# A change to a kernel

A Trainium2 kernel in Tile. Each change is traced through the code before it is run; then its result is given, and at the end why.

## The inputs

From the reference program:

~~~python
D_MODEL = 1024
BATCH = 1
SEQ = 256
DEPTH = 2
GRID_W = 64
CTX_LEN = 256
EPS = 1e-6
N_DIR = 2
D_CONV = D_MODEL // 4
D_MLSTM = D_MODEL // 2
D_LRU = D_MODEL // 4
D_MIX = D_CONV + D_MLSTM + D_LRU
CONV_WIDTH = 31
MLSTM_HEADS = 4
MLSTM_HD = D_MLSTM // MLSTM_HEADS
MLSTM_CHUNK = 128
LRU_HEADS = 4
LRU_BW = D_LRU // LRU_HEADS
LRU_CONV_WIDTH = 4
LRU_C = 8.0
SPLITS = (D_CONV, D_CONV, D_MLSTM, D_MLSTM, D_MLSTM, D_MLSTM,
          N_DIR * MLSTM_HEADS, N_DIR * MLSTM_HEADS, D_LRU, D_LRU)
IN_COLS = sum(SPLITS)
N_GROUPS = 4
EXPERTS_PER_GROUP = 4
N_EXPERTS = N_GROUPS * EXPERTS_PER_GROUP
TOP_K = 2
D_EXPERT = 512
kernel_name = 'hybrid_conv_mlstm_rglru_hmoe_dit'
~~~

The reference program's inputs, by name, type and shape:

~~~text
x: float32 [1, 256, 1024]
c: float32 [1, 1024]
ctx: float32 [1, 256, 1024]
c_ctx: float32 [1024]
w_mod: float32 [2, 1024, 6144]
b_mod: float32 [2, 6144]
norm1_g: float32 [2, 1024]
norm2_g: float32 [2, 1024]
w_in: float32 [2, 1024, 3088]
conv_w: float32 [2, 31, 256]
conv_b: float32 [2, 256]
conv_ln_g: float32 [2, 256]
conv_ln_b: float32 [2, 256]
mlstm_b_i: float32 [2, 2, 4]
mlstm_b_f: float32 [2, 2, 4]
mlstm_norm_g: float32 [2, 512]
lru_conv_w: float32 [2, 2, 4, 256]
lru_conv_b: float32 [2, 2, 256]
lru_w_a: float32 [2, 2, 4, 64, 64]
lru_b_a: float32 [2, 2, 256]
lru_w_x: float32 [2, 2, 4, 64, 64]
lru_b_x: float32 [2, 2, 256]
lru_lambda: float32 [2, 2, 256]
w_out: float32 [2, 1024, 1024]
w_rg: float32 [2, 1024, 4]
b_rg: float32 [2, 4]
w_re: float32 [2, 1024, 16]
b_re: float32 [2, 16]
w_gate: float32 [2, 16, 1024, 512]
w_up: float32 [2, 16, 1024, 512]
w_down: float32 [2, 16, 512, 1024]
final_g: float32 [1024]
~~~

## The kernel

This version passes the check below. Parts that the changes do not touch are left out, as marked.

~~~python
from contextlib import ExitStack
import concourse.bass as bass
import concourse.tile as tile
from concourse import mybir
from concourse._compat import with_exitstack
F32 = mybir.dt.float32
F32R = mybir.dt.float32r
I32 = mybir.dt.int32
AF = mybir.ActivationFunctionType
OP = mybir.AluOpType
AX = mybir.AxisListType
P = 128
D = 1024
KC = 8
NE = 16
EPS = 1e-6
BIG = 1e30
DH = 128
NTAP = 31
C_IDENT, C_MB0, C_MB1, C_TRI0, C_TRI1, C_STRICT, C_IOTA = [128 * i for i in range(7)]
C_MISC = 128 * 7
NCONST = C_MISC + 32
RING = 7
OVER = 3
NPE = 1
BP = (2, 3)
ENGS = [mybir.EngineType.PE, mybir.EngineType.Activation, mybir.EngineType.DVE]
RING2 = (2, 4)
START = {mybir.EngineType.Activation, mybir.EngineType.DVE, mybir.EngineType.Pool, mybir.EngineType.SP}
LOE = ((0, 1), (0, 1), (0, 1), (0, 1))
ORDER = [4 * g + j for j in range(4) for g in (0, 2, 1, 3)]
@with_exitstack
def hybrid_kernel(ctx, tc, x, c, cx, c_ctx, w_mod, b_mod, norm1_g, norm2_g, w_in, conv_w, conv_b, conv_ln_g,
# ... lines 34 to 37 left out
    V, S, G, T = nc.vector, nc.scalar, nc.gpsimd, nc.tensor
    keep = ctx.enter_context(tc.tile_pool(name="keep", bufs=1))
    ring = ctx.enter_context(tc.tile_pool(name="ring", bufs=RING))
    dram = ctx.enter_context(tc.tile_pool(name="dram", bufs=1, space=bass.MemoryType.DRAM))
    box = {}
    def show(name, ap):
        if dbg is not None and name in dbg:
            nc.sync.dma_start(dbg[name], ap)
    Yd = dram.tile([NE - NPE, P, D], F32, name="Yd", tag="Yd")
    cnt = [0]
    def bank(shape=(P, 512)):
        cnt[0] += 1
        return box["ps"].tile(list(shape), F32, tag="ps", name=f"ps{cnt[0]}", bufs=box["nps"])
    def kt(shape, dt=F32, name=None, tag=None, bufs=1):
        return keep.tile(list(shape), dt, name=name, tag=tag or name, bufs=bufs)
# ... lines 53 to 64 left out
    def halves(a):
        return a[0].rearrange("(i p) d -> p i d", p=P)
    def hload(a, name, tag, pool=None):
        t = (pool or keep).tile([P, 2, D], F32, name=name, tag=tag, bufs=1)
        nc.sync.dma_start(t, halves(a))
        return t
    def pair(tag, name, dt=F32):
        return [kt([P, 4, 512], dt, name=f"{name}{h}", tag=f"{tag}{h}") for h in "ab"]
# ... lines 73 to 75 left out
    def rows(a, s, **kw):
        return a.rearrange(s, **kw)
# ... lines 78 to 91 left out
    def load_rows(gi, eng):
        rt = box["rows"][:, gi]
        o = 0
        for name, ap in groups[gi]:
            n = ap.shape[0]
            eng.dma_start(rt[o:o + n, :], ap)
            col[name] = (gi, o, n)
            o += n
        rts.append((rt, o))
    def columns(gi):
        rt, o = rts[gi]
        pc = kt([P, o], name=f"pc{gi}")
        ps = bank()
        T.transpose(ps[:, :o], rt[:o, :], ident[:o, :o])
        V.tensor_copy(pc, ps[:, :o])
        for name, _ in groups[gi]:
            _, o0, n = col[name]
            col[name] = pc[:, o0:o0 + n]
    cS = kt([P, KC, 32], name="cS")
    V.memset(cS, 0.0)
    cwh = kt([P, 2 * NTAP * 2], name="cwh")
# ... lines 113 to 115 left out
    def first_columns():
        columns(0)
        S.activation(cS[:, :, 0], col["c"], AF.Silu)
        S.activation(cS[:, :, 1], col["cc"], AF.Silu)
    def other_columns():
        for gi in (2, 3):
            columns(gi)
        V.tensor_scalar(cwh, col["cw"], 0.5, None, op0=OP.mult)
        for name, t in halfs.items():
            V.tensor_scalar(t, col[name], 0.5, None, op0=OP.mult)
        lam = col["lam"]
        lsp = kt([P, 8], name="lsp")
        lt = kt([P, 8], name="lt")
        V.tensor_scalar(lt, lam, -1.0, 0.0, op0=OP.mult, op1=OP.max)
        V.scalar_tensor_tensor(lsp, lam, -1.0, lam, op0=OP.mult, op1=OP.min)
        S.activation(lsp, lsp, AF.Exp)
        S.activation(lsp, lsp, AF.Ln, bias=onec)
        V.tensor_tensor(lsp, lsp, lt, op=OP.add)
        V.tensor_scalar(scol, lsp, -4.0, None, op0=OP.mult)
        V.tensor_scalar(snh, lsp, 2.0, None, op0=OP.mult)
    bif, brt = [], []
    def load_biases():
        for l in range(2):
            t = kt([P, 16], name=f"bif{l}")
            nc.gpsimd.dma_start(t[:, 0:8], mlstm_b_i[l].rearrange("d h -> (d h)").partition_broadcast(P))
            nc.gpsimd.dma_start(t[:, 8:16], mlstm_b_f[l].rearrange("d h -> (d h)").partition_broadcast(P))
            bif.append(t)
            t = kt([P, 20], name=f"brt{l}")
            nc.gpsimd.dma_start(t[:, 0:4], b_rg[l].partition_broadcast(P))
            nc.gpsimd.dma_start(t[:, 4:20], b_re[l].partition_broadcast(P))
            brt.append(t)
    modc = [kt([P, 48, 2], name=f"modc{l}") for l in range(2)]
    s1 = [kt([P, KC, 2], name=f"s1_{l}") for l in range(2)]
    s2 = [kt([P, KC, 2], name=f"s2_{l}") for l in range(2)]
    wn = [0]
    def wtile(src, shape, pool=None):
        wn[0] += 1
        t = (pool or ring).tile(list(shape), F32, tag="w", name=f"w{wn[0]}")
        nc.sync.dma_start(t, src)
        return t
    def split(eng, hi, lo, raw):
        S.copy(hi, raw)
        eng.tensor_tensor(lo, raw, hi.bitcast(F32), op=OP.subtract)
    def wpair(w, a, lo=None):
        raw = wcols(w, a)
        wn[0] += 1
        return raw, *[(lo if p == "l" and lo is not None else None) or
                      ring.tile([P, KC, 256], F32R, tag="w", name=f"w{wn[0]}{p}") for p in "hl"]
    def whalf(raw, hi, lo, hf):
        sl = slice(4 * hf, 4 * hf + 4)
        split((V, G)[hf], hi[:, sl], lo[:, sl], raw[:, sl])
    def wsplit(w, a):
        r = wpair(w, a)
        for hf in range(2):
            whalf(*r, hf)
        return r[1:]
    def wcols(w, a, n=256):
        return wtile(w[:, a:a + n].rearrange("(k p) f -> p k f", p=P), [P, KC, n])
    def mod_ld(l, q):
        return [wcols(w_mod[l], q * 512 + hf * 256) for hf in range(2)]
    def mod_mm(l, q, tmp, ws=None):
        ps = bank()
        for hf in range(2):
            w = ws[hf] if ws else wcols(w_mod[l], q * 512 + hf * 256)
            for k in range(KC):
                j = k % 4
                T.matmul(ps[32 * j:32 * j + 32, hf * 256:hf * 256 + 256], cS[:, k, :], w[:, k, :],
                         start=(k < 4), stop=(k >= 4))
        mp = tmp.tile([P, 512], F32, tag="t2", name=f"mp{l}_{q}")
        S.copy(mp, ps)
        return mp
    def mod_fin(l, q, mp):
        ps2 = bank([P, 4, P])
        for f in range(4):
            T.transpose(ps2[:, f, :], mp[:, f * P:f * P + P], ident)
        mc = modc[l][:, 4 * q:4 * q + 4, :]
        V.tensor_reduce(mc, ps2.rearrange("p f (j m) -> p f m j", m=32)[:, :, 0:2, :], axis=AX.X, op=OP.add)
        b = col[f"bm{l}"][:, 4 * q:4 * q + 4]
        V.tensor_tensor(mc, mc, b.unsqueeze(2).to_broadcast([P, 4, 2]), op=OP.add)
    def mod_pair(l, q, tmp):
        mod_fin(l, q, mod_mm(l, q, tmp))
    def mod_scale(dst, l, ch, g, a=0, b=KC):
        for m in range(2):
            V.scalar_tensor_tensor(dst[l][:, a:b, m], modc[l][:, 8 * ch + a:8 * ch + b, m], 1.0,
                                   col[g][:, 8 * l + a:8 * l + b], op0=OP.add, op1=OP.mult)
    def gate_rows(l, ch, pool, tag, ms, bufs=1):
        g = {}
        for m in ms:
            t = pool.tile([P, D], F32, tag=tag, name=f"gr{l}_{ch}_{m}", bufs=bufs)
            for hf in range(2):
                ps = bank()
                for f in range(4):
                    k = 8 * ch + 4 * hf + f
                    T.transpose(ps[:, f * P:f * P + P], modc[l][:, k, m:m + 1].to_broadcast([P, P]), ident)
                S.copy(t[:, hf * 512:hf * 512 + 512], ps)
            g[m] = t
        return g
    def rstd_of(h, ss, junk, sq=None):
        if sq is None:
            for i in range(2):
                S.activation(junk[i], h[:, i, :], AF.Square, accum_out=ss[:, 0, i:i + 1])
        else:
            V.tensor_reduce(ss[:, 0, :], sq, axis=AX.X, op=OP.add)
        V.tensor_scalar(ss[:, 1, :], ss[:, 0, :], 1.0 / D, EPS, op0=OP.mult, op1=OP.add)
        G.tensor_tensor(ss[:, 2, :], ss[:, 1, :], mhalf[:, 0:2], op=OP.pow)
        return ss[:, 2]
    def norm_nat(h, xs, r):
        for i in range(2):
            V.tensor_scalar(xs[i], h[i], r[:, i:i + 1], None, op0=OP.mult)
        return xs
    def norm_t(xs, kp):
        ps = bank([P, 2, 2, P])
        for kk in range(2):
            k = 2 * kp + kk
            for i in range(2):
                T.transpose(ps[:, kk, i, :], xs[i][:, k * P:k * P + P], ident)
        return ps
    def norm_ev(ps, kp, m, l, sc, ch, dst, lo, c0, perm, tmp, tag="t2", eng=None, both=None):
        k2 = slice(2 * (kp % 2), 2 * (kp % 2) + 2)
        d = dst[kp // 2][:, k2, c0:c0 + 256]
        if lo is not None:
            cnt[0] += 1
            raw = tmp.tile([P, 2, 256], F32, tag, f"un{cnt[0]}")
# ... lines 239 to 241 left out
        def put(eng, t, kk):
            k = 2 * kp + kk
            o = t[:, kk].rearrange("p (w r) -> p r w", r=4) if perm else t[:, kk]
            if eng is S:
                S.activation(o, srcs[kk], AF.Identity, bias=modc[l][:, 8 * ch + k, m:m + 1],
                             scale=sc[l][:, k, m:m + 1])
            else:
                V.tensor_scalar(o, srcs[kk], sc[l][:, k, m:m + 1], modc[l][:, 8 * ch + k, m:m + 1],
                                op0=OP.mult, op1=OP.add)
# ... lines 251 to 257 left out
        else:
            both.append(([lambda kk=kk: put((S, V)[m], d, kk) for kk in range(2)],
                         [lambda kk=kk: put((V, S)[m], raw, kk) for kk in range(2)],
                         lambda: (eng or V).tensor_tensor(lo[kp // 2][:, k2, c0:c0 + 256], raw, d.bitcast(F32),
                                                          op=OP.subtract)))
            return
        if lo is not None:
            (eng or V).tensor_tensor(lo[kp // 2][:, k2, c0:c0 + 256], raw, d.bitcast(F32), op=OP.subtract)
    def norm_T(xs, m, l, sc, ch, dst, lo, c0, perm, tmp):
        for kp in range(4):
            norm_ev(norm_t(xs, kp), kp, m, l, sc, ch, dst, lo, c0, perm, tmp, eng=(V, G)[LOE[kp][m]])
    def thin0(ps, w, srcs, n, ks, last=True, first=True):
        for si, src in enumerate(srcs):
            for k in ks:
                j = k % 4
                T.matmul(ps[32 * j:32 * j + 32, :n], w[:, k, :], src[k // 4][:, k % 4, :n],
                         start=(first and si == 0 and k < 4), stop=(last and si == len(srcs) - 1 and k >= 4))
    def thin1(w, srcs, nt, tmp, name, ps=None):
        n = nt * P
        if ps is None:
            ps = bank()
            thin0(ps, w, srcs, n, range(KC))
        sb = tmp.tile([P, 512], F32, tag="t2", name=f"{name}s")
        S.copy(sb[:, :n], ps[:, :n])
        return sb
    def thin2(sb, nt):
        ps2 = bank([P, 4, P])
        for i in range(nt):
            T.transpose(ps2[:, i, :], sb[:, i * P:i * P + P], ident)
        return ps2.rearrange("p i (j m) -> p i m j", m=32)[:, 0:nt]
    def mixer(l, hs, fill):
        last = l == 1
        nseq = 1 if last else 2
        NO = 256 * nseq
        nto = 2 * nseq
        with tc.tile_pool(name=f"mx{l}", bufs=1, reuse_waits="tile") as mx, \
                tc.tile_pool(name=f"mp{l}", bufs=1, space=bass.MemoryType.PSUM, reuse_waits="tile") as mps:
            box["ps"], box["nps"] = mps, 8
            NB = {"t2": 4, "t4": 4, "q4": 6, "sm": 4}
            class tmp:
                @staticmethod
                def tile(shape, dt, tag, name, bufs=None):
                    return mx.tile(list(shape), dt, tag=tag, name=name, bufs=bufs or NB[tag])
            def t4(name, shape):
                return tmp.tile(shape, F32, "t4", f"{name}{l}")
            def q4(name, shape):
                return tmp.tile(shape, F32, "q4", f"{name}{l}")
            def t2(name, shape=(P, 512)):
                return tmp.tile(shape, F32, "t2", f"{name}{l}")
            def sm(name, shape, dt=F32, tag=None):
                return mx.tile(list(shape), dt, name=f"{name}{l}", tag=tag or name)
            def pump(n=1):
                for _ in range(n):
                    late = box.pop("late", None)
                    if fill:
                        box["late"] = fill.pop(0)(tmp)
                    if late:
                        late()
            ngh = sm("ngh", [P, 512])
            def ld_ngh():
                nc.sync.dma_start(ngh, mlstm_norm_g[l].partition_broadcast(P))
            def half_ngh():
                V.tensor_scalar(ngh, ngh, 0.5, None, op0=OP.mult)
            def thin_w():
                w = sm("w16", [P, KC, 32])
                V.memset(w, 0.0)
                nc.sync.dma_start(w[:, :, 0:16], w_in[l, :, 2560:2576].rearrange("(k p) e -> p k e", p=P))
                return w
            if l == 0:
# ... lines 327 to 331 left out
                for gi in (2, 3):
                    load_rows(gi, nc.gpsimd)
                load_biases()
                warm = sm("warm", [P, 1])
                S.activation(warm, onec, AF.Silu)
                mw = {0: mod_ld(0, 0)}
                xin = [hload(x, "xl", "hl"), hload(cx, "xc", "B", mx)]
                mw[2] = mod_ld(0, 2)
                w16 = thin_w()
                wx = wpair(w_in[l], 2576, sm("wxl", [P, KC, 256], F32R, tag="C"))
                for q in (1, 3):
                    mw[q] = mod_ld(0, q)
                wg = wpair(w_in[l], 256)
                nc.sync.dma_start(blob[:, P:], consts[:, P:])
                ld_ngh()
                first_columns()
                uh = pair("uT", f"uh{l}", F32R)
                ul = pair("uL", f"ul{l}", F32R)
                xs, pss = [], {}
                def into(m):
                    h = xin[m]
                    x2 = [t4(f"xs{m}{i}", [P, D]) for i in range(2)]
                    xs.append(norm_nat([h[:, i, :] for i in range(2)], x2, rstd_of(h, sm(f"ss{m}", [P, 3, 2]), x2)))
                def turn(kps):
                    for m in range(2):
                        for kp in kps:
                            pss[kp, m] = norm_t(xs[m], kp)
                def ev(kps):
                    both = []
                    for kp in kps:
                        for m in range(2):
                            norm_ev(pss[kp, m], kp, m, l, s1, 0, uh, ul, 256 * m, False, tmp, "q4", (V, G)[m], both)
                    for hi, _, _ in both:
                        for f in hi:
                            f()
                    for _, un, _ in both:
                        for f in un:
                            f()
                    for _, _, lo in both:
                        lo()
                def warm_up(n):
                    for _ in range(n):
                        T.matmul(wps[:, 0:P], ident, ident, start=True, stop=True)
# ... lines 375 to 377 left out
                wps = bank()
                warm_up(7)
                into(0)
                into(1)
                turn((0, 1))
                mp2 = mod_mm(0, 2, tmp, mw[2])
                warm_up(3)
                w0 = [wx[1:]]
                sl = slice(0, 4)
                V.tensor_copy(wx[1][:, sl], wx[0][:, sl])
                G.tensor_tensor(wx[2][:, sl], wx[0][:, sl], wx[1][:, sl].bitcast(F32), op=OP.subtract)
                mod_fin(0, 2, mp2)
                warm_up(6)
                mod_scale(s1, 0, 1, "n1", 0, 4)
                ev((0, 1))
                whalf(*wx, 1)
            else:
                uh, ul = box["u"]
                w16 = thin_w()
                w0 = box["w0"]
                ld_ngh()
                half_ngh()
            def U(u, k):
                return u[k // 4][:, k % 4, :]
            def zT(w, c0, n, ps=None, ks=range(KC), js=range(3)):
                if ps is None:
                    ps = bank()
                hi, lo = w
                for j in js:
                    a, b = ((hi, uh), (lo, uh), (hi, ul))[j]
                    for k in ks:
                        T.matmul(ps[:, :n], a[:, k, c0:c0 + P], U(b, k)[:, :n], start=(j == 0 and k == 0),
                                 stop=(j == 2 and k == KC - 1))
                return ps
            def znat(ws, i):
                ps = bank()
                for hp, (hi, lo) in enumerate(ws):
                    j = 0
                    for a, b in ((hi, uh), (lo, uh), (hi, ul)):
                        for k in range(KC):
                            T.matmul(ps[:, 256 * hp:256 * hp + 256], U(b, k)[:, i * P:i * P + P], a[:, k, :],
                                     start=(j == 0), stop=(j == 3 * KC - 1))
                            j += 1
                return ps
            u32 = [[t.bitcast(F32) for t in u] for u in (uh, ul)]
            gps, zps = None, [None] * 2
            if l == 0:
                zps = [bank() for _ in range(2)]
                gps = wps
                def z_part(ks, js):
                    for ch in range(2):
                        zT(w0[0], ch * P, 512, zps[ch], ks, js)
                lo4, hi4 = range(4), range(4, KC)
                z_part(lo4, (0, 1))
                mp1 = mod_mm(0, 1, tmp, mw[1])
                turn((2, 3))
                mod_fin(0, 1, mp1)
                other_columns()
                thin0(gps, w16, u32[:1], 512, lo4, False)
                mp3 = mod_mm(0, 3, tmp, mw[3])
                warm_up(0)
                mod_fin(0, 3, mp3)
                z_part(lo4, (2,))
                thin0(gps, w16, u32[1:], 512, lo4, False, False)
                mod_scale(s1, 0, 1, "n1", 4, KC)
                ev((2, 3))
                z_part(hi4, (0, 1))
                thin0(gps, w16, u32[:1], 512, hi4, False, False)
                for hf in range(2):
                    whalf(*wg, hf)
                half_ngh()
                z_part(hi4, (2,))
                thin0(gps, w16, u32[1:], 512, hi4, True, False)
                mn.__exit__(None, None, None)
            bd = sm("bd", [P, 2, 2, 2, P])
            V.memset(bd, 0.0)
            for wi, w in enumerate((lru_w_a, lru_w_x)):
                for e in range(2):
                    for d in range(2):
                        nc.sync.dma_start(bd[64 * e:64 * e + 64, wi, d, :, 64 * e:64 * e + 64],
                                          w[l, d].rearrange("(q e) i o -> e i q o", e=2)[e])
            AB = sm("AB", [P, 4, 64])
            Bn = sm("Bn", [P, 4, 8])
# ... lines 461 to 465 left out
            LT = sm("LT", [64, 4])
# ... lines 467 to 474 left out
            def gates1():
                gt["s"] = thin1(w16, u32, 4, tmp, f"g{l}", gps)
            def gates2():
                pg = thin2(gt["s"], 4)
                V.tensor_reduce(ig, pg[:, :, 0:16, :], axis=AX.X, op=OP.add)
                V.tensor_tensor(ig, ig, bif[l][:, None, :].to_broadcast([P, 4, 16]), op=OP.add)
                V.tensor_scalar(fm, ig[:, :, 8:16], 0.0, None, op0=OP.min)
                V.scalar_tensor_tensor(fe, ig[:, :, 8:16], -1.0, ig[:, :, 8:16], op0=OP.mult, op1=OP.min)
                S.activation(fe, fe, AF.Exp)
                S.activation(fe, fe, AF.Ln, bias=onec)
                for d in range(2):
                    V.tensor_tensor(Lf[:, :, 32 * d:32 * d + 4], fm[:, :, 4 * d:4 * d + 4],
                                    fe[:, :, 4 * d:4 * d + 4], op=OP.subtract)
# ... lines 488 to 501 left out
            def gates4():
                AT = t2("AT", (64, 4, P))
# ... lines 504 to 507 left out
                MT = t2("MT", (64, 4, P))
# ... lines 509 to 520 left out
            def gates5():
                pmn = bank([P, 4, 64])
                for i in range(4):
                    T.transpose(pmn[:, i, :], gt["MT"][:, i, :], ident[:64, :64])
                for d in range(2):
                    V.tensor_copy(Mn[:, :, 4 * d:4 * d + 4], pmn[:, :, 32 * d:32 * d + 4])
                V.tensor_tensor(emt, Mn, Bn, op=OP.add)
                S.activation(emt, emt, AF.Exp, scale=-1.0)
# ... lines 529 to 543 left out
            def lru_scan(ch):
# ... lines 545 to 556 left out
                V.scalar_tensor_tensor(th, th, 0.5, ti, op0=OP.mult, op1=OP.mult)
                lo, cxs = slice(0, 256), slice(256, 512)
                V.tensor_tensor_scan(xc[:, 0, cxs], aa[:, 0, cxs], th[:, 0, cxs], 0.0, op0=OP.mult, op1=OP.add)
                V.tensor_tensor_scan(xc[:, 0, lo], aa[:, 0, lo], th[:, 0, lo], xc[:, 0, 511:512],
                                     op0=OP.mult, op1=OP.add)
                V.tensor_tensor_scan(xc[:, 1, cxs][:, ::-1], aa[:, 1, cxs][:, ::-1], th[:, 1, cxs][:, ::-1], 0.0,
                                     op0=OP.mult, op1=OP.add)
                V.tensor_tensor_scan(xc[:, 1, lo][:, ::-1], aa[:, 1, lo][:, ::-1], th[:, 1, lo][:, ::-1],
                                     xc[:, 1, 256:257], op0=OP.mult, op1=OP.add)
                V.tensor_tensor(rh[:, ch, :], xc[:, 0, :NO], xc[:, 1, :NO], op=OP.add)
            cb = t4("cb", [P, 2, nseq, 286])
            G.memset(cb[:, :, :, 0:15], 0.0)
# ... lines 569 to 572 left out
            G.memset(xp[:, :, :, 259:262], 0.0)
            rh = t4("rh", [P, 2, NO])
            if last:
                qT = sm("qT", [P, 4, 256])
            else:
                qT = kt([P, 4, 512], name=f"qT{l}", tag="hl")
            kT = sm("kT", [P, 4, 512], tag="B")
            def z_x(wx):
                gates1()
                for ch in range(2):
                    ps = zps[ch] or zT(wx, ch * P, 512)
                    S.copy(xp[:, ch, :, 3:259], ps.rearrange("p (s t) -> p s t", s=2))
                    if last or ch == 0:
                        (gates2, gates3)[ch]()
                    lru_taps(ch)
            def z_conv(wv, wg, between):
                for ch in range(2):
                    pg = zT(wg, ch * P, NO)
                    tg = t2(f"tg{ch}")
                    S.activation(tg[:, :NO], pg[:, :NO], AF.Tanh, scale=0.5)
                    between[2 * ch]()
                    pv = zT(wv, ch * P, NO)
                    V.scalar_tensor_tensor(cb[:, ch, :, 15:271], tg[:, :NO].rearrange("p (s t) -> p s t", t=256), 1.0,
                                           pv[:, :NO].rearrange("p (s t) -> p s t", t=256), op0=OP.add, op1=OP.mult)
                    between[2 * ch + 1]()
            def z_qk(off, dst, n, scl, between):
                for hp in range(2):
                    w = wsplit(w_in[l], off + 256 * hp)
                    for hh in range(2):
                        ps = zT(w, hh * P, n)
                        S.activation(dst[:, 2 * hp + hh, :n], ps[:, :n], AF.Copy, scale=scl)
                        between[2 * hp + hh]()
                    pump()
            def none():
                pass
            chain = (gates4, lambda: lru_scan(0), gates5, lambda: lru_scan(1))
            if last:
                z_conv(w0[0], w0[1], (none,) * 4)
                z_x(wsplit(w_in[l], 2576))
                z_qk(512, qT, NO, DH ** -0.5, chain)
            else:
                z_x(w0[0])
                chain = (gates3, *chain)
                z_conv(wsplit(w_in[l], 0), wg[1:], chain[:4])
                z_qk(512, qT, NO, DH ** -0.5, (chain[4], none, none, none))
            z_qk(1024, kT, 512, 1.0, (none,) * 4)
            for ch in range(2):
                for j in range(NTAP):
                    wcol = cwh[:, (l * NTAP + j) * 2 + ch:(l * NTAP + j) * 2 + ch + 1]
                    src = cb[:, ch, :, j:j + 256]
                    if j == 0:
                        V.tensor_scalar(acc[:, ch], src, wcol, col["cb"][:, 2 * l + ch:2 * l + ch + 1],
                                        op0=OP.mult, op1=OP.add)
                    else:
                        V.scalar_tensor_tensor(acc[:, ch], src, wcol, acc[:, ch], op0=OP.mult, op1=OP.add)
            wr = kt([P, KC, 32], name=f"wr{l}", tag="wr")
            G.memset(wr, 0.0)
            nc.sync.dma_start(wr[:, :, 0:4], w_rg[l].rearrange("(k p) e -> p k e", p=P))
# ... lines 631 to 633 left out
            def st_tile(i):
                pS = bank([P, 4, P])
                for hd in range(4):
                    T.matmul(pS[:, hd, :], kT[:, hd, i * P:i * P + P], qT[:, hd, i * P:i * P + P],
                             start=True, stop=True)
                STs[i] = tmp.tile([P, 4, P], F32, "st", f"st{l}_{i}", 2)
                S.copy(STs[i], pS)
# ... lines 641 to 647 left out
            def chunk_a(n):
                X2_, kw2, qs2 = (q4(f"{s}{n}", [P, 2, 4, P]) if ok else None
                                 for s, ok in (("X", not last or n >= 2), ("kw", n < 3),
                                               ("qs", n > 0 and (not last or n >= 2))))
                for d in range(2):
                    i = orders[d][n]
                    outp = (i < 2) or not last
                    pM = bank([P, 4, P])
                    for hd in range(4):
                        T.transpose(pM[:, hd, :], Mn[:, i, 4 * d + hd:4 * d + hd + 1].to_broadcast([P, P]), ident)
                    e = P - 1 if d == 0 else 0
                    nx = tmp.tile([P, 16], F32, "nx", f"nx{l}_{n}_{d}", 6)
# ... lines 660 to 676 left out
                    if outp:
                        X = X2_[:, d]
# ... lines 679 to 690 left out
            def chunk_b(n):
                for d in range(2):
                    i, outp, nx, kw, X, qs = ch_[n, d]
                    Cd = Cs[d]
                    if outp:
                        dn = tmp.tile([P, 8], F32, "dn", f"dn{l}_{n}_{d}", 4)
# ... lines 697 to 719 left out
                    if outp:
# ... lines 721 to 723 left out
                        for hd in range(4):
                            src = nums[hd // 2][:, hd % 2, 0:P]
                            o = hacc[:, i, hd * P:hd * P + P]
                            if i not in seen:
                                S.activation(o, src, AF.Copy, scale=dn[:, hd:hd + 1])
                            else:
                                V.scalar_tensor_tensor(o, src, dn[:, hd:hd + 1], o, op0=OP.mult, op1=OP.add)
                        seen.add(i)
            if l == 0:
                z = q4("zero", [P, D])
                G.memset(z, 0.0)
                for n in range(NE - NPE):
                    nc.sync.dma_start(Yd[n, 64:P, :], z[64 * (n % 2):64 * (n % 2) + 64, :])
            wvs = [wsplit(w_in[l], 1536 + 256 * hp) for hp in range(2)]
            def v_tile(i):
                ps = znat(wvs, i)
                S.copy(va[:, i, :, 0:P], ps.rearrange("p (h e) -> p h e", h=4))
            sts = (0, 1) if last else (2, 3, 0, 1)
            if not last:
                st_tile(2)
                st_tile(3)
# ... lines 745 to 760 left out
            def ln_in():
                for i in range(nto):
                    ps = bank([P, 2, P])
                    for ch in range(2):
                        T.transpose(ps[:, ch, :], acc[:, ch].rearrange("p s t -> p (s t)")[:, i * P:i * P + P], ident)
                    flat = ps.rearrange("p c e -> p (c e)")
                    V.bn_stats(bst[:, i, :], flat)
                    V.bn_aggr(bag[:, i, 0:2], bst[:, i, :])
                    V.tensor_scalar(bag[:, i, 2:3], bag[:, i, 1:2], EPS, None, op0=OP.add)
                    G.tensor_tensor(bag[:, i, 3:4], bag[:, i, 2:3], mhalf[:, 0:1], op=OP.pow)
                    V.tensor_scalar(xnat[:, i, :], flat, bag[:, i, 0:1], bag[:, i, 3:4], op0=OP.subtract, op1=OP.mult)
            def unperm(t, *src):
                if last:
                    return (t.rearrange("p (r w) -> p w r", r=4),
                            *(a.rearrange("p (w r) -> p w r", r=4) for a in src))
                return (t, *src)
            def ln_out():
                for ch in range(2):
# ... lines 779 to 782 left out
                    y, th = t2(f"y{ch}"), t2(f"th{ch}")
                    S.activation(th[:, :NO], ps[:, :NO], AF.Tanh, scale=halfs["lg"][:, ci], bias=halfs["lb"][:, ci])
                    S.activation(y[:, :NO], ps[:, :NO], AF.Identity, scale=halfs["lg"][:, ci], bias=halfs["lb"][:, ci])
                    m = t2(f"mc{ch}")
                    o, a, b = unperm(m[:, :NO], th[:, :NO], y[:, :NO])
                    V.scalar_tensor_tensor(o, a, 1.0, b, op0=OP.add, op1=OP.mult)
                    split(V, mixOh[:, ch, :], mixOl[:, ch, :], m[:, :NO])
            wgl = wsplit(w_in[l], 2832)
            mixOh = sm("mixOh", [P, 4, NO], F32R, tag="B")
            mixOl = sm("mixOl", [P, 4, NO], F32R)
            def lru_gate(ch):
                ps = zT(wgl, ch * P, NO)
                g1, g2 = t2(f"g1{ch}"), t2(f"g2{ch}")
                S.copy(g1[:, :NO], ps[:, :NO])
                G.tensor_tensor(g2[:, :NO], g1[:, :NO], g1[:, :NO], op=OP.mult)
                G.tensor_tensor(g2[:, :NO], g2[:, :NO], g1[:, :NO], op=OP.mult)
                V.scalar_tensor_tensor(g2[:, :NO], g2[:, :NO], 0.044715, g1[:, :NO], op0=OP.mult, op1=OP.add)
                S.activation(g2[:, :NO], g2[:, :NO], AF.Tanh, scale=0.7978845608028654)
                V.scalar_tensor_tensor(g1[:, :NO], g2[:, :NO], 1.0, g1[:, :NO], op0=OP.add, op1=OP.mult)
                m = t2(f"ml{ch}")
                o, a, b = unperm(m[:, :NO], rh[:, ch, :], g1[:, :NO])
                V.scalar_tensor_tensor(o, a, 0.5, b, op0=OP.mult, op1=OP.mult)
                split(V, mixOh[:, 2 + ch, :], mixOl[:, 2 + ch, :], m[:, :NO])
            lru_gate(0)
            chunk_b(2)
            chunk_a(3)
            lru_gate(1)
            ln_in()
            wos = [wsplit(w_in[l], 2048 + 256 * hp) for hp in range(2)]
            ogs = {}
            def o_tile(i):
                ps = znat(wos, i)
                ogs[i] = og = t2(f"og{i}")
                S.activation(og, ps, AF.Tanh, scale=0.5)
                V.scalar_tensor_tensor(og, og, 1.0, ngh, op0=OP.add, op1=OP.mult)
            def fin_a(i):
                mst = tmp.tile([P, 4, 6], F32, "mst", f"mst{l}_{i}", 2)
                mag = tmp.tile([P, 4, 4], F32, "mag", f"mag{l}_{i}", 2)
# ... lines 821 to 830 left out
            def fin_b(i):
                ps = bank([P, 4, P])
                for hd in range(4):
                    T.transpose(ps[:, hd, :], hacc[:, i, hd * P:hd * P + P], ident)
                if last:
                    hi, lo = (m.rearrange("p h (r w) -> p h w r", r=4)[:, :, 32 * i:32 * i + 32, :]
                              for m in (mixM[0], mixM[1]))
                    src = ps.rearrange("p h (w r) -> p h w r", r=4)
                    for hd in range(4):
                        split(V, hi[:, hd], lo[:, hd], src[:, hd])
                else:
                    split(V, mixM[0][:, i], mixM[1][:, i], ps)
            chunk_b(3)
            mixM = [None, None]
            if last:
                mixM[0] = sm("mixMh", [P, 4, NO], F32R, tag="C")
                mixM[1] = sm("mixMl", [P, 4, NO], F32R)
            else:
                mixM[0] = sm("mixMh", [P, nto, 4, P], F32R, tag="C")
                mixM[1] = kt([P, nto, 4, P], F32R, name=f"mixMl{l}", tag="hl")
            ot = (0, 1) if last else (2, 3, 0, 1)
            for n, i in enumerate(ot):
# ... lines 853 to 866 left out
            def MX(p, k, i):
                if 2 <= k < 6:
                    return mixM[p][:, k - 2, i * P:i * P + P] if last else mixM[p][:, i, k - 2, :]
                return (mixOh, mixOl)[p][:, k % 4, i * P:i * P + P]
            def w_o(qd, ip):
                if qd not in wo:
# ... lines 873 to 902 left out
    def moe(l, hs, fill):
        last = l == 1
        NT = 2 if last else 4
        NTOK = NT * P
        with tc.tile_pool(name=f"mo{l}", bufs=1, reuse_waits="tile") as mo, \
                tc.tile_pool(name=f"op{l}", bufs=1, space=bass.MemoryType.PSUM, reuse_waits="tile") as ops:
            box["ps"], box["nps"] = ops, 4 if last else 6
            NB = {"t2": 3, "t4": 2, "gr": NT // 2, "sm": 4, "t8": 2, "Y": 2 if last else 3, "Yp": 2}
            yp = "Yp" if last else "t4"
            pec = range(0 if last else NE - NPE, NE)
            def mt(name, shape, dt=F32, tag=None, bufs=1):
                return mo.tile(list(shape), dt, name=f"{name}{l}", tag=tag or name, bufs=bufs)
            class tmp:
                @staticmethod
                def tile(shape, dt, tag, name, bufs=None):
                    return mo.tile(list(shape), dt, tag=tag, name=name, bufs=bufs or NB[tag])
# ... lines 919 to 922 left out
            def ewt(src, shape):
                wn[0] += 1
                ne[0] += 1
                kind = slots[ne[0] % len(slots)]
                if kind == "r":
                    t = ring.tile(list(shape), F32, tag="w", name=f"w{wn[0]}")
                elif kind == "m":
                    t = mo.tile(list(shape), F32, tag="w2", name=f"w{wn[0]}", bufs=RING2[l])
                else:
                    t = kt(shape, name=f"w{wn[0]}", tag=kind)
                nc.sync.dma_start(t, src)
                return t
            def pump(n=1):
                for _ in range(n):
                    late = box.pop("late", None)
                    if fill:
                        box["late"] = fill.pop(0)(tmp)
                    if late:
                        late()
            if not last:
                vh = mt("vh", [P, NT, D], F32R)
            def flush():
                if "late" in box:
                    box.pop("late")()
# ... lines 947 to 960 left out
            def bc(t, n=4):
                return t.unsqueeze(2).to_broadcast([P, NT, n])
            m4 = [mt(f"m4_{j}", [P, NT, 4]) for j in range(6)]
            m1 = [mt(f"m1_{j}", [P, NT]) for j in range(8)]
            def first_max(src, oh, mx_):
                V.tensor_reduce(mx_, src, axis=AX.X, op=OP.max)
                V.tensor_tensor(oh, src, bc(mx_), op=OP.is_ge)
                V.tensor_tensor(oh, oh, d4, op=OP.mult)
                V.tensor_reduce(m1[7], oh, axis=AX.X, op=OP.max)
                V.tensor_tensor(oh, oh, bc(m1[7]), op=OP.is_equal)
# ... lines 971 to 983 left out
            def spread(A, oh):
                V.tensor_tensor(A, ohg.unsqueeze(3).to_broadcast([P, NT, 4, 4]),
                                oh[:, :, None, :].to_broadcast([P, NT, 4, 4]), op=OP.mult)
            V.tensor_tensor(el, oh1, oh2, op=OP.add)
            spread(AA, el)
            AA = AA.rearrange("p i g j -> p i (g j)")
# ... lines 990 to 994 left out
            def onehot(pr):
                P2 = tmp.tile([P, NT, 256], F32R, "t4", f"P2_{l}_{pr}")
                for j in range(2):
                    e = ORDER[2 * pr + j]
                    for i in range(NT):
                        V.tensor_scalar(P2[:, i, j * P:j * P + P], iota1, pm1[:, i, e:e + 1], None, op0=OP.is_equal)
                XT = tmp.tile([P, KC, 256], F32, "t8", f"XT{l}_{pr}")
                st[pr] = XT, P2
# ... lines 1003 to 1093 left out
            X2 = ops.tile([P, 512], F32, name=f"X2_{l}", tag="X2")
            Y2 = ops.tile([P, 512], F32, name=f"Y2_{l}", tag="Y2")
# ... lines 1096 to 1098 left out
            if last:
                X1 = ops.tile([P, 512], F32, name="X1", tag="X1")
                Z.append(ops.tile([P, 512], F32, name="Y3", tag="Y3"))
# ... lines 1102 to 1104 left out
            def ahead(done, less=0):
                while len(wt) < min(6 * NE, 6 * done + len(slots) - less):
                    x, j = divmod(len(wt), 6)
                    e = ORDER[x]
                    if j < 4:
                        w, hf = (w_gate, w_up)[j % 2], j // 2
                        src = w[l, e, 512 * hf:512 * hf + 512, :].rearrange("(k p) f -> p k f", p=P)
                        wt.append(ewt(src, [P, 4, 512]))
                    else:
                        hf = j - 4
                        src = w_down[l, e, 256 * hf:256 * hf + 256, :].rearrange("(k p) f -> p k f", p=P)
                        wt.append(ewt(src, [P, 2, D]))
            def load_w(x):
                g0, u0, g1, u1, d0, d1 = wt[6 * x:6 * x + 6]
                return [g0, g1, u0, u1, d0, d1]
            def gu(x, b, ps, ws):
                XT = st[x // 2][0]
                w, q = (64, 512) if b is None else (32, 256)
                c0 = (x % 2) * P + 32 * (b or 0)
                o0 = 256 * ((b or 0) % 2)
                for k in range(KC):
                    for t in range(P // w):
                        g, f0 = (t, 0) if b is None else (t // 2, 256 * (t % 2))
                        T.matmul(ps[w * t:w * t + w, o0:o0 + q], XT[:, k, c0:c0 + w],
                                 ws[2 * g + k // 4][:, k % 4, f0:f0 + q], start=(k == 0), stop=(k == KC - 1))
            def evac(x, b, ps):
                gs = tmp.tile([P, 512], F32, "t2", f"gs{l}_{x}_{b}")
                if x in pec:
                    V.tensor_tensor(gs.rearrange("p (b f) -> p b f", b=2), ps.rearrange("p (b f) -> p b f", b=2),
                                    Wc[:, x, 2 * b:2 * b + 2].unsqueeze(2).to_broadcast([P, 2, 256]), op=OP.mult)
                else:
                    S.copy(gs, ps)
                return gs
            def act(x, b, gs):
# ... lines 1139 to 1141 left out
                sg = tmp.tile([P, 4, 64], F32, "sg", f"sg{l}_{x}_{b}", 2)
                hT = tmp.tile([P, 4, 64], F32, "hT", f"hT{l}_{x}_{b}", 3)
# ... lines 1144 to 1153 left out
            def down(b, hT, ps, ws):
                w, q = (64, 512) if b == 0 else (32, 256)
                o0 = 256 if b == 2 else 0
                for k in range(4):
                    if b == 0:
                        hk = hT[:, k, :]
                    else:
                        hk = hT[:, 2 * (b - 1) + k % 2, 32 * (k // 2):32 * (k // 2) + 32]
                    for t in range(P // w):
                        T.matmul(ps[w * t:w * t + w, o0:o0 + q], hk, ws[4 + k // 2][:, k % 2, q * t:q * t + q],
                                 start=(k == 0), stop=(k == 3))
            pt_ = {}
            pend = []
            def prep(x):
# ... lines 1168 to 1179 left out
                if last:
                    PT = tmp.tile([P, 2, NT * P], F32R, "PT", f"PT{l}_{x}", 2)
                else:
                    if x == pec[0]:
                        box["PT"] = tmp.tile([P, 2, 2, NT * P], F32R, "t8", f"PT{l}")
                    PT = box["PT"][:, x - pec[0]]
# ... lines 1186 to 1189 left out
            def down_w(b, hT, ws):
                for k in range(4):
                    for h in range(2):
                        r0 = 64 * (h ^ b)
                        T.matmul(Z[h][r0:r0 + 64, :], hT[:, k, :], ws[4 + k // 2][:, k % 2, 512 * h:512 * h + 512],
                                 start=(k == 0), stop=(k == 3))
            def spread_y(x, ms):
                ys = {}
                for m in ms:
                    whole = x == NE - 1
                    if whole:
                        t2 = tmp.tile([P, 2, 512], F32, yp, f"yt{l}_{x}_{m}")
                    for h in range(2):
# ... lines 1203 to 1206 left out
                        t = tmp.tile([P, 512], F32, "Y", f"yt{l}_{x}_{m}{h}")
                        y2 = tmp.tile([P, 2, 512], F32R, yp, f"y2{l}_{x}_{m}{h}")
# ... lines 1209 to 1212 left out
            def totals():
                return [yas[i][:, 0] if yas and i < taken[0] else hs[i // 2][:, i % 2] for i in range(NT)]
            def to_tokens(x, ys, src, dst=None):
                dst = dst or src
                ts = [2 * m + ii for m in range(NT // 2) if (m, 0) in ys for ii in range(2)]
                for i in ts:
                    for h in range(2):
                        ps = bank()
                        pt = pt_[x][:, h, i * P:i * P + P]
                        for j, y in enumerate(ys[i // 2, h]):
                            T.matmul(ps, pt if len(ys[i // 2, h]) == 2 else pt.bitcast(F32), y, start=(j == 0),
                                     stop=(j == len(ys[i // 2, h]) - 1))
                        sl = slice(512 * h, 512 * h + 512)
                        V.tensor_tensor(dst[i][:, sl], src[i][:, sl], ps, op=OP.add)
            def store(x, b, ps, n_s):
                Y = tmp.tile([P, 512], F32, "Y", f"Y{l}_{x}_{b}")
                if b == 0:
                    S.copy(Y, ps)
                    nc.scalar.dma_start(Yd[x, 0:64, :].rearrange("s (h f) -> h s f", f=512), Y)
                else:
                    V.tensor_copy(Y, ps)
                    for c in range(2):
                        s0 = 64 + 32 * c
                        nc.scalar.dma_start(Yd[x, s0:s0 + 32, :].rearrange("s (h f) -> h s f", f=256),
                                            Y[:, 256 * c:256 * c + 256], cond=(n_s > s0))
            def overflow():
                n_any = nc.values_load(cnti[0:1, NE:NE + 1], min_val=0, max_val=NTOK)
                with tc.If(n_any > P):
                    cw = mt("cw", [P, NT, NE + 1])
                    cw2 = mt("cw2", [P, NT, NE])
                    fh = tmp.tile([P, 2, 512], F32, yp, f"fh{l}")
                    V.memset(cw, 0.0)
                    V.scalar_tensor_tensor(cw[:, :, 0:NE], pm1, float(P) + 0.5, Wt, op0=OP.is_gt, op1=OP.mult)
                    with tc.For_i(0, NE, 1) as ei:
                        def lw(w, k, c0):
                            wn[0] += 1
                            t = tmp.tile([P, 512], F32, "Y", f"w{wn[0]}")
                            nc.scalar.dma_start(t, w[l][bass.ds(ei, 1), k * P:k * P + P, c0:c0 + 512]
                                                .rearrange("o p f -> p (o f)"))
                            return t
                        for m in range(NT // 2):
                            for w in (w_gate, w_up):
                                pw = [bank(), bank()]
                                for k in range(KC):
                                    wk = lw(w, k, 0)
                                    vn = tmp.tile([P, 2, P], F32, "sg", f"vn{m}{k}", 2)
# ... lines 1259 to 1265 left out
                                    vk = tmp.tile([P, 2, P], F32, "hT", f"vk{m}{k}", 3)
# ... lines 1267 to 1275 left out
                            for i in range(2):
# ... lines 1277 to 1280 left out
                                ht = tmp.tile([P, 512], F32, "t2", f"ft{m}{i}")
                                V.tensor_copy(ht, pt)
                                hts.append(ht)
                            for hf in range(2):
# ... lines 1285 to 1290 left out
                                for i in range(2):
                                    hh = hs[m][:, i, sl]
                                    yt = tmp.tile([P, 512], F32, "t2", f"fy{m}{hf}{i}")
# ... lines 1294 to 1298 left out
            def fetch():
                Yf = Yd.rearrange("e s d -> (e s) d")
                for i in range(NT):
                    if i % 2 == 0:
                        ya = mt(f"ya{i}", [P, 2, 2, D], tag=("vh", "vl")[i // 2])
                    yas.append(ya[:, i % 2])
                    for cc in range(2):
                        G.indirect_dma_start(out=yas[i][:, cc, :], out_offset=None, in_=Yf,
                                             in_offset=bass.IndirectOffsetOnAxis(ap=rowi[:, cc, i:i + 1], axis=0),
                                             bounds_check=(NE - NPE) * P - 1, oob_is_err=False)
            def gate(ts):
                ps = bank()
                T.matmul(ps[:, 0:2 * NT], ident, wsel.rearrange("p c i -> p (c i)"), start=True, stop=True)
                ws2 = mt(f"ws2{ts[0]}", [P, 2, NT])
                V.tensor_copy(ws2, ps[:, 0:2 * NT].rearrange("p (c i) -> p c i", c=2))
                return ts, ws2
            def take(ts, ws2):
                taken[0] += len(ts)
                for i in ts:
                    h, y = hs[i // 2][:, i % 2, :], yas[i]
                    S.activation(y[:, 0, :], y[:, 0, :], AF.Copy, scale=ws2[:, 0, i:i + 1])
                    for hf in range(2):
                        sl = slice(512 * hf, 512 * hf + 512)
                        V.scalar_tensor_tensor(y[:, 0, sl], y[:, 1, sl], ws2[:, 1, i:i + 1], y[:, 0, sl],
                                               op0=OP.mult, op1=OP.add)
                        V.tensor_tensor(y[:, 0, sl], y[:, 0, sl], gr[i // 2][:, sl], op=OP.mult)
                        G.tensor_tensor(y[:, 0, sl], h[:, sl], y[:, 0, sl], op=OP.add)
            def count(x):
                e = ORDER[x]
                return T.value_load(cnti[0:1, e:e + 1], min_val=0, max_val=NTOK)
            n_next = count(0)
            ahead(0)
            for x in range(NE):
                e = ORDER[x]
                ws = load_w(x)
                if last and x == NE - 2:
                    fin = tmp.tile([P, 2, D], F32, "t8", "fin")
# ... lines 1336 to 1437 left out
            if last:
                ys = spread_y(NE - 1, (0,))
                xn = tmp.tile([P, 2, D], F32, "t8", "xn")
                ss = [tmp.tile([P, 4], F32, "sm", f"fs{i}") for i in range(2)]
# ... lines 1442 to 1459 left out
    def mod_late(l, q, tmp):
        mp = mod_mm(l, q, tmp)
        def fin():
            mod_fin(l, q, mp)
            if (l, q) == (1, 3):
                mod_scale(s1, 1, 1, "n1")
        return fin
# ... lines 1467 to 1472 left out
_INS = ['x', 'c', 'ctx', 'c_ctx', 'w_mod', 'b_mod', 'norm1_g', 'norm2_g', 'w_in', 'conv_w', 'conv_b', 'conv_ln_g',
# ... lines 1474 to 1476 left out
_OUTS = [((1, 256, 1024), 'float32')]
# ... lines 1478 to 1497 left out
def kernel(**inputs):
# ... lines 1499 to 1505 left out
    for name in _INS + ['consts']:
        a = _constants() if name == 'consts' else _np.ascontiguousarray(inputs[name])
        arrays[f"in_{name}_dram"] = a
        args.append(nc.dram_tensor(f"in_{name}_dram", a.shape, _mybir.dt.from_np(a.dtype), kind="ExternalInput").ap())
    for i, (shape, dtype) in enumerate(_OUTS):
        dt = _mybir.dt.from_np(_np.dtype(dtype))
        args.append(nc.dram_tensor(f"out_{i}_dram", shape, dt, kind="ExternalOutput").ap())
# ... lines 1513 to 1518 left out
~~~

## The check

Each version is built for the chip and then run in the instruction-level simulator with its race detector on. The run must end, and the outputs must be finite and agree with the reference within bounds. A version can fail by a data race, a semaphore race, a deadlock, NaN or inf, wrong values, a read of memory that it has not written, or a refusal by the build. The simulator fills memory that was never written with NaN and refuses most reads of bytes that still belong to an earlier tile. Tile gives a tile its slot at its first write; tiles of one tag take their slots in the order in which the code first writes them, while other ready work may be reordered; a deadlock over slots is found when the kernel is built.

## Change 1, to the kernel above

~~~diff
--- before.py
+++ after.py
@@ -156,11 +156,10 @@
     def split(eng, hi, lo, raw):
         S.copy(hi, raw)
         eng.tensor_tensor(lo, raw, hi.bitcast(F32), op=OP.subtract)
-    def wpair(w, a, lo=None):
-        raw = wcols(w, a)
+    def wpair(w, a, raw=None):
+        raw = raw or wcols(w, a)
         wn[0] += 1
-        return raw, *[(lo if p == "l" and lo is not None else None) or
-                      ring.tile([P, KC, 256], F32R, tag="w", name=f"w{wn[0]}{p}") for p in "hl"]
+        return raw, *[ring.tile([P, KC, 256], F32R, tag="w", name=f"w{wn[0]}{p}") for p in "hl"]
     def whalf(raw, hi, lo, hf):
         sl = slice(4 * hf, 4 * hf + 4)
         split((V, G)[hf], hi[:, sl], lo[:, sl], raw[:, sl])
@@ -338,10 +337,11 @@
                 xin = [hload(x, "xl", "hl"), hload(cx, "xc", "B", mx)]
                 mw[2] = mod_ld(0, 2)
                 w16 = thin_w()
-                wx = wpair(w_in[l], 2576, sm("wxl", [P, KC, 256], F32R, tag="C"))
+                wx = [wcols(w_in[l], 2576)] + [sm("wx" + p, [P, KC, 256], F32R, tag=t) for p, t in (("h", "mixOl"), ("l", "C"))]
                 for q in (1, 3):
                     mw[q] = mod_ld(0, q)
                 wg = wpair(w_in[l], 256)
+                wv = wcols(w_in[l], 0)
                 nc.sync.dma_start(blob[:, P:], consts[:, P:])
                 ld_ngh()
                 first_columns()
@@ -387,7 +387,7 @@
                 V.tensor_copy(wx[1][:, sl], wx[0][:, sl])
                 G.tensor_tensor(wx[2][:, sl], wx[0][:, sl], wx[1][:, sl].bitcast(F32), op=OP.subtract)
                 mod_fin(0, 2, mp2)
-                warm_up(6)
+                warm_up(12)
                 mod_scale(s1, 0, 1, "n1", 0, 4)
                 ev((0, 1))
                 whalf(*wx, 1)
@@ -425,22 +425,23 @@
                 zps = [bank() for _ in range(2)]
                 gps = wps
                 def z_part(ks, js):
-                    for ch in range(2):
-                        zT(w0[0], ch * P, 512, zps[ch], ks, js)
+                    for j in js:
+                        for ch in range(2):
+                            zT(w0[0], ch * P, 512, zps[ch], ks, (j,))
                 lo4, hi4 = range(4), range(4, KC)
                 z_part(lo4, (0, 1))
                 mp1 = mod_mm(0, 1, tmp, mw[1])
                 turn((2, 3))
                 mod_fin(0, 1, mp1)
-                other_columns()
-                thin0(gps, w16, u32[:1], 512, lo4, False)
                 mp3 = mod_mm(0, 3, tmp, mw[3])
                 warm_up(0)
+                thin0(gps, w16, u32[:1], 512, lo4, False)
                 mod_fin(0, 3, mp3)
                 z_part(lo4, (2,))
-                thin0(gps, w16, u32[1:], 512, lo4, False, False)
                 mod_scale(s1, 0, 1, "n1", 4, KC)
                 ev((2, 3))
+                other_columns()
+                thin0(gps, w16, u32[1:], 512, lo4, False, False)
                 z_part(hi4, (0, 1))
                 thin0(gps, w16, u32[:1], 512, hi4, False, False)
                 for hf in range(2):
@@ -448,6 +449,9 @@
                 half_ngh()
                 z_part(hi4, (2,))
                 thin0(gps, w16, u32[1:], 512, hi4, True, False)
+                wv = wpair(w_in[l], 0, raw=wv)
+                for hf in range(2):
+                    whalf(*wv, hf)
                 mn.__exit__(None, None, None)
             bd = sm("bd", [P, 2, 2, 2, P])
             V.memset(bd, 0.0)
@@ -613,7 +617,7 @@
             else:
                 z_x(w0[0])
                 chain = (gates3, *chain)
-                z_conv(wsplit(w_in[l], 0), wg[1:], chain[:4])
+                z_conv(wv[1:], wg[1:], chain[:4])
                 z_qk(512, qT, NO, DH ** -0.5, (chain[4], none, none, none))
             z_qk(1024, kT, 512, 1.0, (none,) * 4)
             for ch in range(2):
@@ -789,7 +793,7 @@
                     split(V, mixOh[:, ch, :], mixOl[:, ch, :], m[:, :NO])
             wgl = wsplit(w_in[l], 2832)
             mixOh = sm("mixOh", [P, 4, NO], F32R, tag="B")
-            mixOl = sm("mixOl", [P, 4, NO], F32R)
+            mixOl = sm("mixOl", [P, 4, NO], F32R, tag="mixOl")
             def lru_gate(ch):
                 ps = zT(wgl, ch * P, NO)
                 g1, g2 = t2(f"g1{ch}"), t2(f"g2{ch}")
~~~

### Trace

1. Hunks, in order.
- `wpair`: third parameter becomes `raw`; hi and lo always come from `ring`, tag "w".
- `wx` becomes a list: raw in the ring, "wxh" in mx tag "mixOl", "wxl" in tag "C", each [P, 8, 256].
- `wv = wcols(w_in[l], 0)` is a new early sync DMA into a ring slot, ahead of the blob load.
- `warm_up(6)` becomes `warm_up(12)` on bank `wps`.
- `z_part` runs j outside ch, over banks `zps[0]`, `zps[1]`.
- `other_columns()` and two `thin0` calls move.
- `wv` is split before `mn.__exit__`; `z_conv` takes `wv[1:]`.
- `mixOl` gets an explicit tag.

2. `wpair` and its callers. `raw = raw or wcols(w, a)` tests a tile's truth value. The old `(lo ...) or ring.tile` already did that with an mx tile. If a tile tested false, the weight would merely be loaded again. `wg = wpair(w_in[l], 256)` and `wsplit` pass no third argument. Any caller in left-out lines cannot be seen. Names: `wcols` increments `wn` for the raw tile and `wpair` increments it again, so hi and lo of wv get a fresh number. Resolved.

3. Ring slots, RING = 7, in first-write order: w1, w2 (q=0), w3, w4 (q=2), w5 (wx raw), w6, w7 (q=1), w8, w9 (q=3), wg raw, wv raw, wg hi, wg lo, wv hi, wv lo. The first seven fill the ring. w8 and w9 need q=0's readers, which lie in left-out lines. They needed them before too, because the old wx hi is written only later, at `V.tensor_copy(wx[1][:, sl], ...)`. wg raw is the tenth write and needs w3. wv raw is the eleventh and needs w4. Both w3 and w4 are read in `mod_mm(0, 2, tmp, mw[2])`, hf 0 and then hf 1.

4. Can the new sync DMA close a cycle? The blob load `blob[:, P:]` now stands behind wv raw, hence possibly behind w4's release. Suppose something needed by `mod_mm(0, 2)` came from blob columns past P: `mhalf` is used in `into(0)`, and PE's `turn((0, 1))` precedes `mod_mm(0, 2)`. Where `mhalf` lives is not printed. However, in the version above the blob load already stood behind wg raw, which needed w3, released by that same `mod_mm(0, 2)` after the same `turn`. hf 1 adds only w4's load (issued earlier on sync) and `cS`, which hf 0 also uses. So the added wait depends on nothing that the old wait did not already depend on. The cycle question closes on that pair of lines.

5. Later slots. wg hi and lo are written in `whalf(*wg, hf)`, after `mod_mm(0, 1)`, `mod_mm(0, 3)` and `whalf(*wx, 1)`; w1 to w9 then have no pending reader later in the code. Live: wg raw, wv raw, wg hi, wg lo, then wv hi, wv lo, which is six of seven. In `z_qk`, hp 0: both raws are done, so wg and wv pairs (4) plus raw, hi, lo make seven. hp 1 needs slots released by hp 0's split and by `z_conv`, both earlier in the code. No tile waits on a release that comes after it.

6. Tag "mixOl", bufs=1. `sm` uses `tag or name`, where name "mixOl" was already the tag, so the last hunk alters nothing. wxh takes 8*256*4 = 8192 bytes; mixOl for l=0 takes 4*512*4 = 8192. The slot does not grow. First writes: wxh at the `V.tensor_copy`, mixOl in `split(V, mixOh[:, 2 + ch, :], mixOl[:, 2 + ch, :], ...)` inside `lru_gate(0)` or in `ln_out`. wxh's last reader is `z_part(hi4, (2,))` or `(0, 1)`, well before either, and `z_x` with `zps` set skips `zT`. The release depends on PE work that needs nothing of mixOl. For l=1 no wx tile is made. Tag "C" keeps its order, wxl before mixMh. Some tiles are made in left-out lines, so a total cannot be formed; no tag of mx or ring is enlarged.

7. Are wxh's bytes complete before use? Half 0 (k 0..3) is written by V, with lo by G; half 1 by `whalf(*wx, 1)` through `S.copy` and G's subtract. `z_part(lo4, ...)` reads k 0..3 and `z_part(hi4, ...)` k 4..7, each after its writer. `w0 = [wx[1:]]` is a two-element list and `hi, lo = w` unpacks it. GpSimd's operands are all SBUF.

8. `z_part` accumulation. First trip: j=0, ch 0: k=0 has start on zps[0]; then ch 1 starts zps[1]; j=1 for both has no start. A middle trip, `z_part(lo4, (2,))`, has neither flag. Last: j=2, k=7 stops. The Trainium skill's PSUM page states that `first_mm` clears only the bank holding the output, and these are two banks, so interleaving ch loses no partial sum.

9. `thin0` on `gps = wps`. warm_up(12) writes wps[:, 0:128] with start and finishes on PE before the first `thin0`; the skill says matmuls complete in program order. The first `thin0` (srcs `u32[:1]`, lo4) starts each quadrant j at k<4. It now follows `mod_mm(0, 3)`, which uses another bank. The next, `u32[1:]`, has first=False, then the hi4 pair, with last=True at the end. `warm_up(0)` issues nothing, so no start falls inside the group. ul's lo4 part comes from `ev((0, 1))`, before either place.

10. `other_columns` after `ev((2, 3))`. Which reader between the old and new place needs columns of groups 2 or 3? `mod_fin(0, 3)` reads `col["bm0"]` and `mod_scale` reads `col["n1"]`; both names were already read as columns earlier, in `mod_fin(0, 2)` and `mod_scale(s1, 0, 1, "n1", 0, 4)`, before `other_columns` in either version. `ev` prints only `modc` and `s1`; part of `norm_ev` is unseen. `cwh`, `halfs`, `scol` serve later code. The call still precedes `mn.__exit__`, in case the rows live there.

11. PSUM banks, eight: wps, two zps, four from `turn((2, 3))` make seven, leaving one for `mod_mm` and `mod_fin` in succession, each released by its copy or reduce. The two banks of `columns` now come after `ev((2, 3))` can release four, so pressure falls.

12. `z_conv(wv[1:], wg[1:], ...)`: hi and lo of columns 0..255, both halves split, V on k 0..3 and G on k 4..7. This is the same content as `wsplit(w_in[l], 0)`. The l=1 branch never names `wv`.

13. Weighing: the riskiest new access is wv raw's early DMA, whose slot wait is w4; it is closed by `mod_mm(0, 2, tmp, mw[2])`, which already gated the preceding wg raw. Next is wxh sharing mixOl's slot, closed by its last `z_part` read before `lru_gate(0)`. Residual doubt lies in unseen space and callers. The forecast is that the version passes.

Verdict before the run: it passes the check (chance of passing: 84 in 100).

### Result

The version passed the check.

## Why change 1 passed

A near version deadlocked:

~~~text
DeadlockException: Deadlock detected!
Tile wr1_8671 (needed by I-8672, InstMemset from kernel.py::634) is waiting for a slot of tag 'wr' of pool 'keep' (bufs=1); all of that tag's slots are held by wr0_1213.
Tile cb0_540 (needed by I-541, InstMemset from kernel.py::573) is waiting for a slot of tag 't4' of pool 'mx0' (bufs=4); all of that tag's slots are held by xs000_209, xs010_210, xs100_218, xs110_219.
Tile w6h_144 (needed by I-269, InstTensorCopy from kernel.py::388) is waiting for a slot of tag 'w' of pool 'ring' (bufs=7); all of that tag's slots are held by w10_151, w11_153, w13_157, w5_142, w7_145, w8_147, w9_149.
[cut]
~~~

From that version to this one:

~~~diff
--- before.py
+++ after.py
@@ -157,9 +157,8 @@
         S.copy(hi, raw)
         eng.tensor_tensor(lo, raw, hi.bitcast(F32), op=OP.subtract)
-    def wpair(w, a, lo=None, raw=None):
+    def wpair(w, a, raw=None):
         raw = raw or wcols(w, a)
         wn[0] += 1
-        return raw, *[(lo if p == "l" and lo is not None else None) or
-                      ring.tile([P, KC, 256], F32R, tag="w", name=f"w{wn[0]}{p}") for p in "hl"]
+        return raw, *[ring.tile([P, KC, 256], F32R, tag="w", name=f"w{wn[0]}{p}") for p in "hl"]
     def whalf(raw, hi, lo, hf):
         sl = slice(4 * hf, 4 * hf + 4)
@@ -339,5 +338,5 @@
                 mw[2] = mod_ld(0, 2)
                 w16 = thin_w()
-                wx = wpair(w_in[l], 2576, sm("wxl", [P, KC, 256], F32R, tag="C"))
+                wx = [wcols(w_in[l], 2576)] + [sm("wx" + p, [P, KC, 256], F32R, tag=t) for p, t in (("h", "mixOl"), ("l", "C"))]
                 for q in (1, 3):
                     mw[q] = mod_ld(0, q)
@@ -795,5 +794,5 @@
             wgl = wsplit(w_in[l], 2832)
             mixOh = sm("mixOh", [P, 4, NO], F32R, tag="B")
-            mixOl = sm("mixOl", [P, 4, NO], F32R)
+            mixOl = sm("mixOl", [P, 4, NO], F32R, tag="mixOl")
             def lru_gate(ch):
                 ps = zT(wgl, ch * P, NO)
~~~

The fragile place is the ring, tag "w", with RING = 7. The added early load `wv = wcols(w_in[l], 0)` takes a slot long before its split reads it.

In the near version the message lists all seven holders: w5 (wx raw), w7 and w8 (q=1), w9 and w10 (q=3), w11 (wg raw) and w13 (wv raw). The waiter is w6h, wx's hi half, first written by `V.tensor_copy(wx[1][:, sl], wx[0][:, sl])`. None of the seven can be freed first. w5 is read by the split that writes w6h. w7 to w10 are freed by `mod_mm(0, 1, ...)` and `mod_mm(0, 3, ...)`, which the code places after `z_part(lo4, (0, 1))`, a reader of w6h. w11 and w13 wait for still later splits. The message does not name what keeps that order, but the check's rule for one tag gives it: the `zps` banks, first written by that `z_part`, precede the bank of `mod_mm(0, 1, ...)` in tag "ps". The cb0 and wr1 waits look like consequences.

In the kernel before the change there was no wv load: six held, and w6h took the seventh slot.

Here `[sm("wx" + p, ...)]` puts wxh in mx tag "mixOl". The same seven raw tiles may fill the ring, but the next "w" request is wg hi, after both `mod_mm` calls. The rule, that a tile gets its slot at first write and a tag has a fixed count, comes from the stated check and the message.

On a chip. No chip run of this version is shown, and a pass in the simulator leaves that open.

The trace in hindsight. Steps 3, 5 and 6 decided it: the ring's first-write list without wxh, six of seven slots live after the wv split, and 8192 bytes for wxh in a slot of 8192. One detail of step 7 is false: `w0 = [wx[1:]]` is a one-element list, and the two-element list that `hi, lo = w` unpacks is its item `w0[0]`; the outcome does not turn on it.

The emphasis missed the main risk. Step 13 closes the wv load by `mod_mm(0, 2, tmp, mw[2])`, yet that line stands in the near version too, which deadlocked; it lets the load start but does not free a slot for wx hi. No step counts the ring at the `V.tensor_copy`, seven held.

Step 3 rests on unseen readers of q=0, step 10 partly on unseen `norm_ev`. The pass settles, for the checker, the doubts about space, callers and names.

To carry over. When a load into a fixed-size tile ring is moved earlier, count the slots held at each later first write of that tag, and check that some holder's last reader does not itself depend on that write.
